# Residual block: gated convolution, gated recurrence, mixing projection and gated feed-forward

A Trainium2 kernel in Tile, and a series of changes to it. Each change is traced through the code, then its result is given.

The kernel normalises 512 rows of width 1024, projects them into a gated depthwise-convolution branch and a gated linear-recurrence branch, mixes the two with a residual, and applies a gated feed-forward and a final norm. The fp32 operands of the weight products are split into a high and a low float32r part, and such a product is, apart from stacked gate rows, three matmuls; the mixing and most feed-forward products use a seven-product block scheme whose quarter sums are made on the chip. Weights stream as a list of chunks: `emit_chunk` loads a `raw` tile, `split_to` writes its parts into an `hl` tile, and `weights` keeps emission four chunks ahead of the matmuls. Elementwise work runs on the vector, scalar and GpSimd engines, and some intermediate sums are parked in DRAM tiles. Dependencies between tile accesses are tracked and turned into waits, while the pools' slot counts limit how many tiles of a tag are live.

## The inputs

The reference program's inputs, by name, type and shape:

~~~text
x: float32 [1, 512, 1024]
norm1_g: float32 [1, 1024]
w_in: float32 [1, 1024, 6656]
b_in: float32 [1, 6656]
conv_dw_w: float32 [1, 31, 1024]
conv_dw_b: float32 [1, 1024]
conv_ln_g: float32 [1, 1024]
conv_ln_b: float32 [1, 1024]
conv_w_out: float32 [1, 1024, 1024]
conv_b_out: float32 [1, 1024]
lru_conv_w: float32 [1, 4, 1280]
lru_conv_b: float32 [1, 1280]
lru_wa: float32 [1, 16, 80, 80]
lru_ba: float32 [1, 1280]
lru_wx: float32 [1, 16, 80, 80]
lru_bx: float32 [1, 1280]
lru_lambda: float32 [1, 1280]
lru_w_out: float32 [1, 1280, 1024]
w_mix_out: float32 [1, 1024, 1024]
norm2_g: float32 [1, 1024]
ffn_w1: float32 [1, 1024, 2816]
ffn_w3: float32 [1, 1024, 2816]
ffn_w2: float32 [1, 2816, 1024]
norm_f_g: float32 [1024]
~~~

## The kernel

This version passes the check below.

~~~python
from contextlib import ExitStack
import concourse.bass as bass
import concourse.tile as tile
from concourse import mybir
from concourse.masks import make_identity
from concourse._compat import with_exitstack
F32 = mybir.dt.float32
F32R = mybir.dt.float32r
AF = mybir.ActivationFunctionType
ALU = mybir.AluOpType
P = 128
T = 512
D = 1024
DC = 1024
DR = 1280
DF = 2816
KC = 31
KL = 4
EPS = 1e-6
LRU_C = 8.0
NH, HB = 16, 80
NT = T // P
ND = D // P
NR = DR // P
NF = DF // P
SLOTS, SHORT, GATES = 59, 5, 6
RAW = 6
HL = 5
AHEAD = 4
WARM = 12
FEW, MANY = 32, 112
LAG = 12
PLAIN, FIRST = 0, (1, 2)
EARLY_SUMS, SUMS_AHEAD = 4, 3
SUMS_AT, SUMS_STEP, SUMS_LAG = 4, 3, 2
ROWS = [
    ("norm1_g", 8), ("b_in", 52), ("conv_dw_b", 8), ("conv_ln_g", 8), ("conv_ln_b", 8),
    ("conv_b_out", 8), ("lru_conv_b", 10), ("lru_ba", 10), ("lru_bx", 10),
    ("lru_lambda", 10), ("norm2_g", 8), ("lru_conv_w", 40),
    ("conv_dw_w", 248),
]
def gate_pieces():
    out = []
    for j in range(5):
        lo, hi = P * j, P * (j + 1)
        heads = range(lo // HB, (hi - 1) // HB + 1)
        main, runs, blocks, at = [], [], [], 0
        for h in heads:
            c0, c1 = max(lo, HB * h), min(hi, HB * (h + 1))
            main.append((c0 - lo, c1 - c0, c0 - lo, c1 - c0, h, c0 - HB * h, c0 - HB * h))
            for r0, r1 in ((HB * h, c0), (c1, HB * (h + 1))):
                if r1 > r0:
                    assert r0 // P == (r1 - 1) // P
                    runs.append((at, r1 - r0, r0 // P, r0 % P))
                    blocks.append((at, r1 - r0, c0 - lo, c1 - c0, h, r0 - HB * h, c0 - HB * h))
                    at += r1 - r0
        assert at == (112 if j % 2 else FEW)
        out.append((main, runs, blocks))
    return out
@with_exitstack
def tile_block(ctx, tc, a, out):
    nc = tc.nc
    pool = lambda name, bufs, **k: ctx.enter_context(tc.tile_pool(name=name, bufs=bufs, **k))
    consts = pool("consts", 1)
    raws = pool("raws", RAW)
    hls = pool("hls", HL)
    psum = pool("psum", 6, space=bass.MemoryType.PSUM)
    psum2 = pool("psum2", 2, space=bass.MemoryType.PSUM)
    def tiles(tag, bufs):
        p_ = pool(tag, bufs)
        return lambda name, dtype=F32: p_.tile([P, T], dtype, tag=tag, name=name)
    longt, shortt, gatet = tiles("long", SLOTS), tiles("short", SHORT), tiles("gate", GATES)
    def pairt(name, dtype=F32R):
        return longt(f"{name}h", dtype), longt(f"{name}l", dtype)
    def bank(name):
        return psum.tile([P, T], F32, tag="mm", name=name)
    def bank2(name):
        return psum2.tile([P, T], F32, tag="cv", name=name)
    vec, act, pe, pool_e = nc.vector, nc.scalar, nc.tensor, nc.gpsimd
    newest = {}
    def sub(eng, o, x, y):
        return eng.tensor_tensor(out=o, in0=x, in1=y, op=ALU.subtract)
    def split_to(h, l, full, eng, copy=act.copy):
        copy(h, full)
        last = sub(eng, l, full, h.bitcast(F32))
        if eng is pool_e:
            newest["sub"] = last.ins
        return h, l
    def split(name, full, eng, p_=None, copy=act.copy):
        p_ = p_ or pairt(name)
        return split_to(*p_, full, eng, copy)
    chunks = []
    held = {}
    emitted = [0]
    def wchunk(key, src, kt, cols, where="hl", lo=pool_e, after=None):
        chunks.append((key, src, kt, cols, where, lo, after))
    def emit_chunk():
        key, src, kt, cols, where, lo, after = chunks[emitted[0]]
        emitted[0] += 1
        n = kt * cols
        if where == "made":
            raw = src()
        else:
            raw = raws.tile([P, 1024], F32, tag="raw", name=f"raw_{key}")
        rv = raw[:, :n]
        if where == "made":
            pass
        elif callable(src):
            src(raw)
        else:
            newest["load"] = nc.sync.dma_start(rv.rearrange("p (k n) -> p k n", k=kt), src).ins
        if where != "long":
            hl = hls.tile([P, 2, 1024], F32R, tag="hl", name=f"hl_{key}")
            h, l = split_to(hl[:, 0, :n], hl[:, 1, :n], rv, lo)
            if after:
                after(rv, h)
            held[key] = (h.rearrange("p (k n) -> p k n", k=kt), l.rearrange("p (k n) -> p k n", k=kt))
        else:
            held[key] = [
                split_to(longt(f"{key}h{i}", F32R), longt(f"{key}l{i}", F32R), rv[:, i * T : (i + 1) * T], lo)
                for i in range(2)
            ]
    def emit_to(n):
        while emitted[0] < min(len(chunks), n):
            emit_chunk()
    def weights(key, ahead=AHEAD):
        i = next(i for i, c in enumerate(chunks) if c[0] == key)
        emit_to(i + 1 + ahead)
        return held.pop(key)
    w_in = a["w_in"][0].rearrange("(k p) n -> p k n", p=P)
    def w_in_chunk(m):
        wchunk(f"in{m}", w_in[:, :, m * P : (m + 1) * P], ND, P)
    GLU, RX, RG, GA, GB = 0, 16, 26, 36, 44
    pieces = gate_pieces()
    gate_view = lambda v: v.rearrange("p (g e n) -> p g e n", g=2, e=2)
    def gate_chunk(j):
        main, runs, blocks = pieces[j % 5]
        def load(raw):
            pool_e.memset(raw[:, :512], 0.0)
            v = gate_view(raw[:, :512])
            for gi, name in enumerate(("lru_wa", "lru_wx")):
                for ei, blk in ((0, main), (1, blocks)):
                    for r, nr, c, ncol, h, hr, hc in blk:
                        nc.sync.dma_start(v[r : r + nr, gi, ei, c : c + ncol], a[name][0, h + 8 * (j // 5), hr : hr + nr, hc : hc + ncol])
        def below(rv, h):
            if j % 5 % 2 == 0:
                x, y_ = (gate_view(v)[:, :, 1, :] for v in (rv, h))
                vec.tensor_copy(y_[FEW : 2 * FEW], x[:FEW])
                sub(pool_e, y_[2 * FEW : 3 * FEW], x[:FEW], y_[:FEW].bitcast(F32))
        wchunk(f"gate{j}", load, 1, 512, after=below)
    ORDER = """u0 u1 rx0 rx1 gb0 rx2 u2 g0 rx3 gb1 g1 u3 rx4 g2 gb2 r0 r1 u4 g3 rx5 rg0 g4 rx6 rg1 u5 r2 r3 g5 rx7
        gb3 rg2 rx8 g6 rg3 u6 r4 r5 g7 rx9 gb4 rg4 u7 g8 r6 r7 rg5 gb5 g9 rg6 gb6 r8 r9 rg7 gb7 ga0 rg8 ga1 rg9
        ga2 ga3 ga4 ga5 ga6 ga7""".split()
    ORDER = [(t.rstrip("0123456789"), int(t.lstrip("abcdefghijklmnopqrstuvwxyz"))) for t in ORDER]
    for kind, j in ORDER:
        if kind == "g":
            gate_chunk(j)
        elif kind == "u":
            w_in_chunk(GLU + j)
            w_in_chunk(GLU + 8 + j)
        elif kind != "r":
            w_in_chunk({"rx": RX, "rg": RG, "gb": GB, "ga": GA}[kind] + j)
    lru_out = a["lru_w_out"][0].rearrange("(k p) n -> p k n", p=P)
    for j in range(8):
        for hf in range(2):
            wchunk(f"lo{j}_{hf}", lru_out[:, 5 * hf : 5 * hf + 5, j * P : (j + 1) * P], 5, P, lo=vec)
    conv_out = a["conv_w_out"][0].rearrange("(k p) n -> p k n", p=P)
    for j in [0, 4, 1, 5, 2, 6, 3, 7]:
        wchunk(f"co{j}", conv_out[:, :, j * P : (j + 1) * P], ND, P, lo=vec)
    dram = ctx.enter_context(tc.tile_pool(name="dram", bufs=1, space=bass.MemoryType.DRAM))
    class Quartered:
        def __init__(self, name, w, kh, lo, parts=()):
            self.name, self.w, self.kh = name, w, kh
            self.parts = {n: [None] * kh for n in parts}
            kept = [n for n in ("t2", "t1", "t4", "t3") if n not in parts]
            self.sums = [dram.tile([P, len(kept) * T], F32, tag=f"{name}s_{k}", name=f"{name}s_{k}") for k in range(kh)]
            self.at = {}
            def quarter(n, k):
                if n[0] == "t":
                    return self.sums_at(n, k)
                i, h = int(n[1]) - 1, int(n[2]) - 1
                return w[:, k + kh * i, h * T : (h + 1) * T]
            def chunk(key, of):
                def load(raw_t):
                    for i, q in enumerate(of):
                        nc.sync.dma_start(raw_t[:, i * T : (i + 1) * T], quarter(*q))
                for i, q in enumerate(of):
                    self.at[q] = (f"{name}{key}", i)
                wchunk(f"{name}{key}", load, len(of), T, lo=lo)
            for p_ in (("b11", "t1", "b21"), ("t2", "t3", "b22"), ("t4",)):
                p_ = [n for n in p_ if n not in parts]
                for k in range(kh):
                    if len(p_) % 2 and k % 2 == 0:
                        chunk(f"{p_[-1]}_{k}", [(p_[-1], i) for i in (k, k + 1) if i < kh])
                    if len(p_) > 1:
                        chunk(f"{p_[0]}_{k}", [(n, k) for n in p_[:2]])
        def sums_at(self, n, k, c0=0, c1=T):
            at = T * [n_ for n_ in ("t2", "t1", "t4", "t3") if n_ not in self.parts].index(n)
            return self.sums[k][:, at + c0 : at + c1]
        def order(self):
            return [j for k in range(self.kh) for j in (k, k + self.kh)]
        def get(self, k, *names, ahead=AHEAD):
            out = []
            for n in names:
                if n in self.parts:
                    out.append(self.parts[n][k])
                    continue
                key, i = self.at[n, k]
                if key not in self.loaded:
                    self.loaded[key] = weights(key, ahead)
                h, l = self.loaded[key]
                out.append((h[:, i, :], l[:, i, :]))
            return out
        loaded = {}
        def make_sums(self, k):
            q = [raws.tile([P, 1024], F32, tag="raw", name=f"{self.name}ws{k}_{i}") for i in range(2)]
            for i, v in enumerate(q):
                nc.sync.dma_start(v, self.w[:, k + self.kh * i, :])
            (q11, q12), (q21, q22) = ((v[:, :T], v[:, T:]) for v in q)
            sub(vec, q22, q22, q12)
            sub(vec, q12, q12, q11)
            vec.tensor_tensor(out=q11, in0=q22, in1=q11, op=ALU.add)
            sub(vec, q21, q21, q11)
            for n, v in (("t1", q12), ("t2", q11), ("t3", q22), ("t4", q21)):
                if n in self.parts:
                    self.parts[n][k] = split(f"{self.name}{n}{k}", v, vec)
                else:
                    nc.sync.dma_start(self.sums_at(n, k), v)
    mixq = Quartered("mx", a["w_mix_out"][0].rearrange("(k p) n -> p k n", p=P), ND // 2, vec, ("t1", "t4"))
    w1 = a["ffn_w1"][0].rearrange("(k p) n -> p k n", p=P)
    w3 = a["ffn_w3"][0].rearrange("(k p) n -> p k n", p=P)
    KF = NF // 2
    def f_quarter(n, k, w_, c0, c1):
        c, j = 4 * (int(n[1]) - 1), k + KF * (int(n[2]) - 1)
        return w_[:, c + c0 : c + c1, j * P : (j + 1) * P]
    f_raw = {}
    def f_load(n, k):
        raw = raws.tile([P, 1024], F32, tag="raw", name=f"raw_f{n}_{k}")
        for i, w_ in enumerate((w1, w3)):
            nc.sync.dma_start(raw[:, i * T : (i + 1) * T].rearrange("p (k n) -> p k n", k=4), f_quarter(n, k, w_, 0, 4))
        f_raw[n, k] = raw
        return raw
    def f_sums(k):
        q11, q12, q21, q22 = (f_raw[n, k] for n in ("b11", "b12", "b21", "b22"))
        sub(pool_e, q22, q22, q12)
        sub(pool_e, q12, q12, q11)
        pool_e.tensor_tensor(out=q11, in0=q22, in1=q11, op=ALU.add)
        sub(pool_e, q21, q21, q11)
        for n, v in (("t1", q12), ("t2", q11), ("t3", q22), ("t4", q21)):
            f_raw[n, k] = v
    def f_chunk(n, k):
        def source():
            if n[0] == "t":
                return f_raw[n, k]
            if n == "b22":
                f_load("b12", k)
            return f_load(n, k)
        wchunk(f"f{n}_{k}", source, 8, P, "made", vec, (lambda rv, h: f_sums(k)) if n == "b22" else None)
    def plain_chunks(k):
        for j in (k, k + KF):
            wchunk(f"f1_{j}", w1[:, :, j * P : (j + 1) * P], ND, P, lo=vec)
            wchunk(f"f3_{j}", w3[:, :, j * P : (j + 1) * P], ND, P, lo=vec)
    for k in FIRST:
        f_chunk("b11", k)
        f_chunk("b21", k)
    plain_chunks(PLAIN)
    for k in range(KF):
        if k != PLAIN:
            for n in ("b22", "t2", "t1", "t3", "t4") if k in FIRST else ("b11", "b21", "b22", "t2", "t1", "t3", "t4"):
                f_chunk(n, k)
    outq = Quartered("o", a["ffn_w2"][0].rearrange("(k p) n -> p k n", p=P), NF // 2, vec)
    def make_out_sums():
        todo = [(k, c) for k in range(KF) for c in (0, 256)]
        sums_due = []
        n = 0
        while todo or sums_due:
            if sums_due and n >= sums_due[0][0]:
                sums_due.pop(0)[1]()
            if todo and n >= SUMS_AT and (n - SUMS_AT) % SUMS_STEP == 0:
                k, c = todo.pop(0)
                raw = raws.tile([P, 1024], F32, tag="raw", name=f"ows{k}_{c}")
                with tc.issue_after(newest["load"]):
                    for i in range(2):
                        nc.sync.dma_start(
                            raw[:, 512 * i : 512 * i + 512].rearrange("p (h n) -> p h n", h=2),
                            outq.w[:, k + KF * i, :].rearrange("p (h n) -> p h n", h=2)[:, :, c : c + 256],
                        )
                def sums(raw=raw, k=k, c=c):
                    q11, q12, q21, q22 = (raw[:, 256 * m : 256 * m + 256] for m in range(4))
                    with tc.issue_after(newest["sub"]):
                        sub(pool_e, q22, q22, q12)
                        sub(pool_e, q12, q12, q11)
                        pool_e.tensor_tensor(out=q11, in0=q22, in1=q11, op=ALU.add)
                        sub(pool_e, q21, q21, q11)
                        pool_e.dma_start(
                            outq.sums[k][:, :].rearrange("p (m n) -> p m n", m=4)[:, :, c : c + 256],
                            raw.rearrange("p (m n) -> p m n", m=4),
                        )
                sums_due.append((n + SUMS_LAG, sums))
            n += 1
            yield
    x2_kept = [[dram.tile([P, T], F32, tag=f"x2k{t}{h}", name=f"x2k{t}{h}") for h in range(2)] for t in range(NT)]
    n_rows = sum(n for _, n in ROWS)
    n_first = ROWS[0][1] + ROWS[1][1]
    par = consts.tile([P, n_rows], F32, name="par")
    row_at = lambda c: (0, c) if c < n_first else (1 + (c - n_first) // P, (c - n_first) % P)
    at, col, parts = 0, {}, []
    for name, n in ROWS:
        col[name] = at
        src = a[name]
        src = src.rearrange("l k (c p) -> (l k c) p", p=P) if len(src.shape) == 3 else src.rearrange("l (c p) -> (l c) p", p=P)
        done = 0
        while done < n:
            m = min(n - done, P - row_at(at + done)[1])
            parts.append((at + done, m, src[done : done + m, :]))
            done += m
        at += n
    rowt = [longt(f"rows{b}") for b in range(row_at(n_rows - 1)[0] + 1)]
    def load_rows(i):
        lo, m, src = parts[i]
        b, r = row_at(lo)
        nc.sync.dma_start(rowt[b][r : r + m, :P], src)
    x_nat = a["x"].rearrange("b (t p) d -> p (b t) d", p=P)
    xt = [[longt(f"x{t}{h}") for h in range(2)] for t in range(NT)]
    def load_x(t):
        for h in range(2):
            nc.sync.dma_start(xt[t][h], x_nat[:, t, h * T : (h + 1) * T])
    eps_t = consts.tile([P, 1], F32, name="eps_t")
    vec.memset(eps_t, EPS)
    warm = consts.tile([P, 1], F32, name="warm")
    act.activation(warm, eps_t, AF.Sqrt)
    ident = consts.tile([P, P], F32, name="ident")
    make_identity(nc, ident)
    ones = consts.tile([P, P], F32, name="ones")
    vec.memset(ones, 1.0)
    onesr = consts.tile([P, P], F32R, name="onesr")
    act.copy(onesr, ones)
    wp = bank2("warm")
    for _ in range(WARM):
        pe.matmul(wp[:, :P], ones, ones, start=True, stop=True)
    first = [i for i, (lo, _, _) in enumerate(parts) if lo < n_first]
    load_x(0)
    load_x(1)
    for i in first:
        load_rows(i)
    def rows_turned(c0, c1):
        pt = bank2(f"par_ps{c0}")
        for c in range(c0, c1, P):
            m = min(P, c1 - c)
            pe.transpose(pt[:, c - c0 : c - c0 + m], rowt[row_at(c)[0]][:m, :P], ident[:m, :m])
        vec.tensor_copy(par[:, c0:c1], pt[:, : c1 - c0])
    def pc(name, i):
        return par[:, col[name] + i : col[name] + i + 1]
    def mm3(ps, ws, xs, lo_last=False):
        n = 3 * len(ws)
        i = 0
        three = [((wh, xh), (wh, xl), (wl, xh)) for (wh, wl), (xh, xl) in zip(ws, xs)]
        if lo_last:
            three = [q[:2] for q in three] + [q[2:] for q in three]
        for l, r in (q for qs in three for q in qs):
            pe.matmul(ps, l, r, start=i == 0, stop=i == n - 1)
            i += 1
    def w_tiles(key, kt, ahead=AHEAD):
        h, l = weights(key, ahead)
        return [(h[:, k, :], l[:, k, :]) for k in range(kt)]
    stats = consts.tile([P, 3 * NT, 3], F32, name="stats")
    n_stats = [0]
    def rstd_begin(half, junk):
        i = n_stats[0]
        n_stats[0] += 1
        ss, r = stats[:, i, :2], stats[:, i, 2:3]
        act.activation(junk, half, AF.Square, accum_out=ss[:, 0:1])
        vec.tensor_scalar(out=ss[:, 0:1], in0=ss[:, 0:1], scalar1=1.0 / D, scalar2=EPS, op0=ALU.mult, op1=ALU.add)
        return ss, r
    def rstd_end(begun, half, junk):
        ss, r = begun
        act.activation(junk, half, AF.Square, accum_out=ss[:, 1:2])
        act.activation(r, ss[:, 1:2], AF.Sqrt, scale=1.0 / D, bias=ss[:, 0:1])
        vec.reciprocal(r, r)
        return r
    def rstd_of(halves, junk, between=None):
        begun = rstd_begin(halves[0], junk[0])
        if between:
            between()
        return rstd_end(begun, halves[1], junk[1])
    def turn_half(name, rows, gname, dest, hf, bk, some=range(ND)):
        cs = slice(hf * 256, hf * 256 + 256)
        for c in some:
            ps = bk[c % len(bk)](f"{name}{hf}{c}")
            for t in range(2):
                src = rows[2 * hf + t][c // 4][:, (c % 4) * P : (c % 4 + 1) * P]
                pe.transpose(ps[:, t * P : (t + 1) * P], src, ident)
            g = pc(gname, c)
            h, l = (v[:, cs] for v in dest[c])
            act.activation(h, ps[:, :256], AF.Copy, scale=g)
            last = vec.scalar_tensor_tensor(out=l, in0=ps[:, :256], scalar=g, in1=h.bitcast(F32), op0=ALU.mult, op1=ALU.subtract)
        return last.ins
    def parts_of(pair_tiles, cs=slice(0, T)):
        return [(h[:, cs], l[:, cs]) for h, l in pair_tiles]
    h1p = [pairt(f"h1{c}") for c in range(ND)]
    def norm1_rows(t):
        junk = [shortt(f"n1j{t}{h}") for h in range(2)]
        r = rstd_of(xt[t], junk)
        for h in range(2):
            vec.tensor_scalar(out=xt[t][h], in0=xt[t][h], scalar1=r, scalar2=None, op0=ALU.mult)
    HALVES = [slice(0, 256), slice(256, 512)]
    EARLY = 2
    EARLY_IN = [(GLU + j + 8 * o) for j in range(EARLY) for o in range(2)]
    early = []
    def early_mm(i, hf):
        m = EARLY_IN[i]
        if hf == 0:
            early.append((m, w_tiles(f"in{m}", ND, 0), bank(f"z{m}")))
        _, ws, ps = early[i]
        mm3(ps[:, HALVES[hf]], ws, parts_of(h1p, HALVES[hf]), lo_last=hf == 0)
    ET = mybir.EngineType
    with tc.manual_schedule(engines={ET.PE, ET.Activation, ET.DVE, ET.SP}):
        norm1_rows(0)
        norm1_rows(1)
        rows_turned(0, n_first)
        emit_to(1)
        turn_half("tx", xt, "norm1_g", h1p, 0, [bank, bank, bank, bank2])
        emit_to(2)
        load_x(2)
        load_x(3)
        norm1_rows(2)
        norm1_rows(3)
        emit_to(3)
        for i in range(len(parts)):
            if i not in first:
                load_rows(i)
        early_mm(0, 0)
        early_mm(1, 0)
        turn_half("tx", xt, "norm1_g", h1p, 1, [bank2, bank, bank])
        emit_to(4)
        early_mm(2, 0)
        early_mm(3, 0)
        rows_turned(n_first, n_rows)
        for i in range(4):
            early_mm(i, 1)
    h1 = parts_of(h1p)
    lam = par[:, col["lru_lambda"] : col["lru_lambda"] + NR]
    sm = consts.tile([P, 6, NR], F32, name="sm")
    ab, e, s, s2, po, c4 = (sm[:, i, :] for i in range(6))
    vec.tensor_scalar(out=e, in0=lam, scalar1=-1.0, scalar2=None, op0=ALU.mult)
    vec.tensor_tensor(out=ab, in0=lam, in1=e, op=ALU.max)
    vec.tensor_scalar(out=c4, in0=e, scalar1=0.0, scalar2=None, op0=ALU.max)
    act.activation(e, ab, AF.Exp, scale=-1.0)
    vec.tensor_scalar(out=s, in0=e, scalar1=2.0, scalar2=None, op0=ALU.add)
    vec.reciprocal(s, s)
    vec.tensor_tensor(out=s, in0=s, in1=e, op=ALU.mult)
    vec.tensor_tensor(out=s2, in0=s, in1=s, op=ALU.mult)
    n_terms = 9
    vec.tensor_scalar(out=po, in0=s2, scalar1=1.0 / (2 * n_terms - 1), scalar2=1.0 / (2 * n_terms - 3), op0=ALU.mult, op1=ALU.add)
    for k in range(n_terms - 3, -1, -1):
        vec.tensor_tensor(out=po, in0=po, in1=s2, op=ALU.mult)
        vec.tensor_scalar(out=po, in0=po, scalar1=1.0 / (2 * k + 1), scalar2=None, op0=ALU.add)
    vec.tensor_tensor(out=po, in0=po, in1=s, op=ALU.mult)
    vec.scalar_tensor_tensor(out=c4, in0=po, scalar=2.0, in1=c4, op0=ALU.mult, op1=ALU.add)
    c8 = consts.tile([P, NR], F32, name="c8")
    vec.tensor_scalar(out=c8, in0=c4, scalar1=-LRU_C / 2, scalar2=None, op0=ALU.mult)
    vec.tensor_scalar(out=c4, in0=c4, scalar1=-LRU_C / 4, scalar2=None, op0=ALU.mult)
    bh = consts.tile([P, 2, NR], F32, name="bh")
    for g, name in enumerate(("lru_ba", "lru_bx")):
        vec.tensor_scalar(out=bh[:, g, :], in0=par[:, col[name] : col[name] + NR], scalar1=0.5, scalar2=None, op0=ALU.mult)
    def b_in(m):
        return pc("b_in", m)
    ready = {m: ps for m, _, ps in early}
    def in_mm(m):
        if m in ready:
            return ready.pop(m)
        ws = w_tiles(f"in{m}", ND)
        ps = bank(f"z{m}")
        mm3(ps, ws, h1)
        return ps
    u = []
    un = []
    def dw(c, s):
        return pc("conv_dw_w", (KC - 1 - s) * 8 + c)
    def beside():
        tot = None
        for c0 in range(0, 8, 2):
            while len(u) < c0 + 2:
                yield
            cs = (c0, c0 + 1)
            acc = {}
            for c in cs:
                acc[c] = bank2(f"cv{c}")
                act.activation(acc[c], u[c], AF.Identity, scale=dw(c, 0), bias=pc("conv_dw_b", c))
            for s in range(1, KC):
                for c in cs:
                    vec.scalar_tensor_tensor(out=acc[c][:, s:], in0=u[c][:, : T - s], scalar=dw(c, s), in1=acc[c][:, s:], op0=ALU.mult, op1=ALU.add)
                    yield
            for c in cs:
                act.copy(u[c], acc[c])
                yield
        uc = u
        def column_mean(name, tot, scale):
            ps = bank2(f"{name}p")
            for i, v in enumerate(tot):
                pe.matmul(ps, onesr, v, start=i == 0, stop=i == 1)
            act.activation(ps, ps, AF.Copy, scale=scale)
            return ps
        def pause(n):
            for _ in range(n):
                yield
        tot = longt("lnmt")
        vec.tensor_tensor(out=tot, in0=uc[0], in1=uc[1], op=ALU.add)
        for c in range(2, 8):
            yield
            vec.tensor_tensor(out=tot, in0=tot, in1=uc[c], op=ALU.add)
        tot = split("lnms", tot, vec)
        yield from pause(LAG)
        mean = column_mean("lnm", tot, 1.0 / DC)
        yield
        tot = longt("lnvt")
        for c in range(8):
            sub(vec, uc[c], uc[c], mean)
            q = tot if c == 0 else shortt(f"sq{c}")
            act.activation(q, uc[c], AF.Square)
            yield
            if c:
                vec.tensor_tensor(out=tot, in0=tot, in1=q, op=ALU.add)
                yield
        tot = split("lnvs", tot, vec)
        yield from pause(LAG)
        rs = column_mean("lnv", tot, 1.0 / DC)
        act.activation(rs, rs, AF.Sqrt, bias=eps_t)
        vec.reciprocal(rs, rs)
        yield from pause(5)
        for c in range(8):
            vec.tensor_tensor(out=uc[c], in0=uc[c], in1=rs, op=ALU.mult)
            yield
            act.activation(uc[c], uc[c], AF.Silu, scale=pc("conv_ln_g", c), bias=pc("conv_ln_b", c))
            un.append(split(f"un{c}", uc[c], vec))
            yield
    side = beside()
    def run_beside(n):
        for _ in range(n):
            next(side, None)
    def glu(j):
        pv = in_mm(GLU + j)
        run_beside(6 if j > 1 else 0)
        pg = in_mm(GLU + 8 + j)
        sg = shortt(f"sg{j}")
        act.activation(sg, pg, AF.Sigmoid, bias=b_in(GLU + 8 + j))
        uj = longt(f"u{j}")
        vec.scalar_tensor_tensor(out=uj, in0=pv, scalar=b_in(GLU + j), in1=sg, op0=ALU.add, op1=ALU.mult)
        u.append(uj)
        run_beside(6 if j else 0)
    xb, xbp = [], []
    def rx(j):
        ps = in_mm(RX + j)
        act.activation(ps, ps, AF.Identity, bias=b_in(RX + j))
        o = longt(f"xb{j}")
        lw = lambda s: pc("lru_conv_w", (KL - 1 - s) * NR + j)
        act.activation(o, ps, AF.Identity, scale=lw(0), bias=pc("lru_conv_b", j))
        for s in range(1, KL):
            vec.scalar_tensor_tensor(out=o[:, s:], in0=ps[:, : T - s], scalar=lw(s), in1=o[:, s:], op0=ALU.mult, op1=ALU.add)
        xb.append(o)
        p_ = pairt(f"xb{j}")
        split(f"xb{j}", o, vec, p_)
        xbp.append(p_)
        ext_in(j)
    ext = {}
    def ext_in(i):
        g5, i5 = i - i % 5, i % 5
        for j5 in range(5):
            for at_, nr, tl, r0 in pieces[j5][1]:
                if tl != i5:
                    continue
                key = g5 + j5
                if key not in ext:
                    ext[key] = pairt(f"ext{key}") if j5 % 2 else (longt(f"ext{key}", F32R),)
                src = [v[r0 : r0 + nr, :].bitcast(F32) for v in xbp[i]]
                places = [(0, at_, 0), (1, at_, 1)] if j5 % 2 else [(0, at_ + FEW * k, k % 2) for k in range(3)]
                for d, at0, k in places:
                    nc.sync.dma_start(ext[key][d][at0 : at0 + nr, :].bitcast(F32), src[k])
    hs = xb
    def gates(j):
        hv, lv = (gate_view(v[:, 0, :]) for v in weights(f"gate{j}"))
        j5 = j % 5
        banks = []
        for g in range(2):
            ps = bank(f"g{j}_{g}")
            (wh, oh), (wl, ol) = ((v[:, g, 0, :], v[:, g, 1, :]) for v in (hv, lv))
            xh, xl = xbp[j]
            mms = [(wh, xh), (wh, xl), (wl, xh)]
            if j5 % 2:
                eh, el = ext[j]
                mms += [(l[:MANY], r[:MANY]) for l, r in ((oh, eh), (oh, el), (ol, eh))]
            else:
                mms.append((oh[: 3 * FEW], ext[j][0][: 3 * FEW]))
            for k, (l, r) in enumerate(mms):
                pe.matmul(ps, l, r, start=k == 0, stop=k == len(mms) - 1)
            banks.append(ps)
        r_, i_ = banks
        th = gatet(f"th{j}")
        act.activation(th, r_, AF.Tanh, scale=0.5, bias=bh[:, 0, j : j + 1])
        act.activation(i_, i_, AF.Tanh, scale=0.5, bias=bh[:, 1, j : j + 1])
        A = gatet(f"ea{j}")
        act.activation(A, th, AF.Exp, scale=c8[:, j : j + 1], bias=c8[:, j : j + 1])
        act.activation(r_, th, AF.Tanh, scale=c4[:, j : j + 1], bias=c4[:, j : j + 1])
        vec.scalar_tensor_tensor(out=r_, in0=A, scalar=1.0, in1=r_, op0=ALU.add, op1=ALU.mult)
        vec.scalar_tensor_tensor(out=xb[j], in0=i_, scalar=1.0, in1=xb[j], op0=ALU.add, op1=ALU.mult)
        vec.tensor_scalar(out=A, in0=r_, scalar1=1.0, scalar2=None, op0=ALU.add)
        vec.scalar_tensor_tensor(out=th, in0=A, scalar=1.0, in1=r_, op0=ALU.add, op1=ALU.mult)
        rec[j] = A, th
    rec = {}
    def recur(j):
        A, m2 = rec.pop(j)
        mu = bank(f"mu{j}")
        act.activation(mu, m2, AF.Sqrt, scale=-0.25)
        vec.tensor_tensor(out=mu, in0=xb[j], in1=mu, op=ALU.mult)
        vec.tensor_tensor_scan(xb[j], A, mu, 0.0, op0=ALU.mult, op1=ALU.add)
    sgb, sga = [None] * 8, [None] * 8
    def sig(base, j, dest, name):
        ps = in_mm(base + j)
        dest[j] = longt(f"{name}{j}")
        act.activation(dest[j], ps, AF.Sigmoid, bias=b_in(base + j))
    y = []
    def rg(j):
        ps = in_mm(RG + j)
        act.activation(ps, ps, AF.Gelu_apprx_tanh, bias=b_in(RG + j))
        vec.tensor_tensor(out=ps, in0=hs[j], in1=ps, op=ALU.mult)
        y.append(split(f"y{j}", ps, vec))
    sums_steps = make_out_sums()
    for kind, j in ORDER:
        next(sums_steps, None)
        if kind == "u":
            glu(j)
        elif kind == "rx":
            rx(j)
            run_beside(4)
        elif kind == "g":
            gates(j)
        elif kind == "r":
            recur(j)
        elif kind == "rg":
            rg(j)
            run_beside(6)
        elif kind == "gb":
            sig(GB, j, sgb, "sgb")
            run_beside(6)
        else:
            sig(GA, j, sga, "sga")
            run_beside(8)
    for j in range(8):
        ws = w_tiles(f"lo{j}_0", 5) + w_tiles(f"lo{j}_1", 5)
        ps = bank(f"yb{j}")
        mm3(ps, ws, y)
        vec.tensor_tensor(out=sgb[j], in0=ps, in1=sgb[j], op=ALU.mult)
        run_beside(8)
        next(sums_steps, None)
        if j in (2, 4, 6):
            mixq.make_sums(j // 2 - 1)
    yb = sgb
    run_beside(1000)
    for _ in sums_steps:
        pass
    add = lambda o, x, y: vec.tensor_tensor(out=o, in0=x, in1=y, op=ALU.add)
    LO, HI = HALVES
    class Sevenfold:
        def __init__(self, q):
            self.q, self.uv, self.ops = q, {}, {}
            self.name, self.kh = q.name, q.kh
        def tile(self, j, make):
            k, i = j % self.kh, j // self.kh
            if i == 0:
                self.uv[k] = longt(f"{self.name}u{k}"), longt(f"{self.name}v{k}")
            for dst, cs in zip(self.uv[k], HALVES):
                make(cs, dst[:, HALVES[i]])
            if i and self.name != "o":
                self.pair(k)
        def pair(self, k):
            n = self.name
            if k in self.ops:
                return
            ua, va = self.uv[k]
            u_ = split(f"{n}us{k}", ua, vec)
            s1 = shortt(f"{n}s1{k}")[:, LO]
            add(s1, va[:, LO], va[:, HI])
            sp = longt(f"{n}s1p{k}", F32R)
            split_to(sp[:, LO], sp[:, HI], s1, vec)
            e = (gatet if n == "o" and k < GATES else longt)(f"{n}e{k}")
            sub(vec, e[:, HI], ua[:, LO], va[:, LO])
            sub(vec, va[:, LO], s1, ua[:, LO])
            sub(vec, e[:, LO], ua[:, HI], va[:, LO])
            self.ops[k] = u_, sp, e, va
        def product(self, banks, i, x_, w_, start, stop, again=False):
            (xh, xl), (wh, wl) = x_, w_
            ts = slice(i * P, (i + 1) * P)
            for n, (l_, r_) in enumerate(((xh, wh), (xh, wl), (xl, wh))):
                pe.matmul(banks[i], l_[:, ts], r_, start=start and n == 0, stop=stop and n == 2, skip_group_check=again)
        def run(self, sums, begun, end):
            n, kh, get = self.name, self.kh, self.q.get
            quarter = lambda p_, cs: tuple(v[:, cs] for v in p_)
            plus = lambda t, h, b_: add(sums[t][h], b_, sums[t][h])
            late = []
            r1, r2, r5 = ([bank(f"{n}{r}{i}") for i in range(2)] for r in ("r1", "r2", "r5"))
            for k in range(kh):
                for kk in range(min(kh, k + 1 + SUMS_AHEAD)):
                    self.pair(kk)
                wb21, wb11, wt1 = get(k, "b21", "b11", "t1")
                u_, sp, e, va = self.ops[k]
                todo = [(r1, quarter(u_, LO), wb11), (r2, quarter(u_, HI), wb21), (r5, (sp[:, LO], sp[:, HI]), wt1)]
                ends = k == kh - 1
                order = [(r, i) for i in range(2) for r in (0, 1)] + [(2, 0), (2, 1)] if ends else [(r, i) for r in range(3) for i in range(2)]
                for r, i in order:
                    self.product(todo[r][0], i, *todo[r][1:], k == 0, ends)
                    if ends and r == 1:
                        plus(i, 0, r1[i])
                        plus(i, 0, r2[i])
                late.append((split(f"{n}eb{k}", e, vec), split(f"{n}vb{k}", va, vec)))
                if k == 0:
                    begun()
            r2, r7 = [bank(f"{n}r3{i}") for i in range(2)], [bank2(f"{n}r7{i}") for i in range(2)]
            def second(k, wb22, wt2, wt3):
                e, va = late[k]
                todo = [(r7, quarter(e, HI), wt3), (r1, quarter(va, LO), wt2), (r2, quarter(e, LO), wb22)]
                ends = k == kh - 1
                order = [(r, i) for i in range(2) for r in (1, 2)] + [(0, 0), (0, 1)] if ends else [(r, i) for r in range(3) for i in range(2)]
                for r, i in order:
                    self.product(todo[r][0], i, *todo[r][1:], r != 1 and k == 0, ends, r == 1)
            def third(i, ks):
                for k in ks:
                    self.product(r1, i, quarter(late[k][1], HI), *get(k, "t4"), False, k == kh - 1, True)
            for k in range(kh - 1):
                second(k, *get(k, "b22", "t2", "t3"))
                if k == 0:
                    for i in range(2):
                        plus(i, 1, r5[i])
                        plus(2 + i, 1, r5[i])
            act.activation(warm, late[-1][1][0][:, :1].bitcast(F32), AF.Sqrt, scale=0.0, bias=eps_t)
            last = get(kh - 1, "b22", "t2", "t3", ahead=AHEAD - 1)
            end(lambda: second(kh - 1, *last), plus, r1, r2, r7, third)
    m7 = Sevenfold(mixq)
    for n, j in enumerate(mixq.order()):
        ws = w_tiles(f"co{j}", ND)
        ps = bank(f"ya{j}")
        mm3(ps, ws, un)
        o = sga[j]
        vec.scalar_tensor_tensor(out=o, in0=ps, scalar=pc("conv_b_out", j), in1=o, op0=ALU.add, op1=ALU.mult)
        m7.tile(j, lambda cs, dst: add(dst, o[:, cs], yb[j][:, cs]))
        if n == 0:
            mixq.make_sums(3)
    x2 = [[longt(f"x2{t}{h}") for h in range(2)] for t in range(NT)]
    for t in range(NT):
        for h in range(2):
            nc.sync.dma_start(x2[t][h], x_nat[:, t, h * T : (h + 1) * T])
    h2p = [pairt(f"h2{c}") for c in range(ND)]
    xs = []
    def mix_end(second, plus, r1, r2, r7, third):
        sc = [[longt(f"xs{t}{h}") for h in range(2)] for t in range(NT)]
        xs.extend(sc)
        begun = [rstd_begin(x2[t][0], sc[t][0]) for t in range(2)]
        def scaled(t, h):
            r = rstd_end(begun[t], x2[t][h], sc[t][h])
            for i in range(2):
                vec.tensor_scalar(out=sc[t][i], in0=x2[t][i], scalar1=r, scalar2=None, op0=ALU.mult)
                nc.sync.dma_start(x2_kept[t][i][:, :], x2[t][i])
        with tc.manual_schedule(engines={ET.PE, ET.Activation, ET.DVE}):
            second()
            plus(0, 1, r1[0])
            plus(0, 1, r2[0])
            plus(2, 1, r1[0])
            plus(1, 1, r1[1])
            plus(1, 1, r2[1])
            plus(3, 1, r1[1])
            for t in range(2):
                scaled(t, 1)
            for i in range(2):
                third(i, range(2))
            for q in range(2):
                turn_half("th", xs, "norm2_g", h2p, 0, [bank], range(4 * q, 4 * q + 4))
                for i in range(2):
                    third(i, [2 + q])
            for i in range(2):
                plus(2 + i, 1, r7[i])
                plus(2 + i, 0, r7[i])
            begun.extend(rstd_begin(x2[t][1], sc[t][1]) for t in (2, 3))
            emit_to(emitted[0] + 1)
            for i in range(2):
                plus(2 + i, 0, r1[i])
            for t in (2, 3):
                scaled(t, 0)
    m7.run(x2, lambda: None, mix_end)
    o7 = Sevenfold(outq)
    def ffn_out(j, p1, p3):
        s_ = shortt(f"si{j}")
        act.activation(s_, p1, AF.Silu)
        o7.tile(j, lambda cs, dst: vec.tensor_tensor(out=dst, in0=s_[:, cs], in1=p3[:, cs], op=ALU.mult))
    def f_product(ps, k, x_, w_, again=False, ahead=AHEAD):
        h, l = weights(f"f{w_}_{k}", ahead)
        for i in range(2):
            for c, (xh, xl) in enumerate(x_):
                for m, (lw, rx_) in enumerate(((h, xh), (h, xl), (l, xh))):
                    pe.matmul(
                        ps[:, HALVES[i]], lw[:, 4 * i + c, :], rx_, start=not (again or i or c or m),
                        stop=bool(i and c == 3 and m == 2), skip_group_check=True,
                    )
    first = {}
    for k in FIRST:
        first[k] = bank(f"fr1_{k}"), bank(f"fr2_{k}")
        for i, (ps, w_) in enumerate(zip(first[k], ("b11", "b21"))):
            f_product(ps, k, parts_of(h2p[4 * i : 4 * i + 4], HALVES[0]), w_, ahead=0)
    turned = turn_half("th", xs, "norm2_g", h2p, 1, [bank2])
    h2 = parts_of(h2p)
    with tc.issue_after(turned):
        emit_to(emitted[0] + 3)
    f_in = {n: [] for n in ("a11", "a12", "a22", "s1", "s2", "s3", "s4")}
    def f_inputs():
        for k in range(4):
            a1, a2 = [longt(f"hf{c}") for c in (k, k + 4)]
            for v, c in ((a1, k), (a2, k + 4)):
                pool_e.tensor_tensor(out=v, in0=h2p[c][0].bitcast(F32), in1=h2p[c][1].bitcast(F32), op=ALU.add)
            g = [longt(f"hs{k}_{i}") for i in range(2)]
            s1, s2, s3, s4 = (v[:, cs] for v in g for cs in HALVES)
            add(s1, a1[:, HI], a2[:, HI])
            sub(vec, s2, s1, a1[:, LO])
            sub(vec, s3, a1[:, LO], a1[:, HI])
            sub(vec, s4, a2[:, LO], s2)
            s12, s34 = [split(f"hs{k}_{i}", v, vec) for i, v in enumerate(g)]
            for n, p_, cs in (
                ("a11", h2p[k], LO), ("a12", h2p[k + 4], LO), ("a22", h2p[k + 4], HI),
                ("s1", s12, LO), ("s2", s12, HI), ("s3", s34, LO), ("s4", s34, HI),
            ):
                f_in[n].append(tuple(v[:, cs] for v in p_))
    with tc.issue_after(turned):
        f_inputs()
    def begun(k, r1, r2):
        c11 = shortt(f"c11_{k}")
        act.copy(c11, r1)
        add(c11, r2, c11)
        u_, v_ = o7.uv[k] = longt(f"ou{k}"), longt(f"ov{k}")
        f_out(c11, u_[:, LO])
    def f_out(c, dst):
        act.activation(c[:, LO], c[:, LO], AF.Silu)
        vec.tensor_tensor(out=dst, in0=c[:, LO], in1=c[:, HI], op=ALU.mult)
    for k in FIRST:
        begun(k, *first[k])
    for j in (PLAIN, PLAIN + KF):
        p1, p3 = bank(f"f1_{j}"), bank(f"f3_{j}")
        mm3(p1, w_tiles(f"f1_{j}", ND), h2)
        mm3(p3, w_tiles(f"f3_{j}", ND), h2)
        ffn_out(j, p1, p3)
    def ffn_seven(k):
        def product(ps, x_, w_, again=False):
            f_product(ps, k, f_in[x_], w_, again)
        if k in FIRST:
            r1 = first[k][0]
        else:
            r1, r2 = bank(f"fr1_{k}"), bank2(f"fr2_{k}")
            product(r1, "a11", "b11")
            product(r2, "a12", "b21")
            begun(k, r1, r2)
        u_, v_ = o7.uv[k]
        r3, r5, r7 = bank(f"fr3_{k}"), bank2(f"fr5_{k}"), bank(f"fr7_{k}")
        product(r3, "s4", "b22")
        product(r1, "s2", "t2", True)
        q = shortt(f"q_{k}")
        act.copy(q, r1)
        product(r5, "s1", "t1")
        add(q, r5, q)
        c12 = shortt(f"c12_{k}")
        add(c12, r3, q)
        f_out(c12, u_[:, HI])
        product(r7, "s3", "t3")
        c21 = shortt(f"c21_{k}")
        act.copy(c21, r7)
        add(q, r7, q)
        f_out(q, v_[:, HI])
        product(r1, "a22", "t4", True)
        add(c21, r1, c21)
        f_out(c21, v_[:, LO])
    for k in range(KF):
        if k != PLAIN:
            ffn_seven(k)
        if k < EARLY_SUMS:
            o7.pair(k)
    x2 = [[longt(f"x2b{t}{h}") for h in range(2)] for t in range(NT)]
    gf = pairt("gf", F32)
    o_nat = out.rearrange("b (t p) d -> p (b t) d", p=P)
    def loads():
        for t in range(NT):
            for h in range(2):
                nc.sync.dma_start(x2[t][h], x2_kept[t][h][:, :])
        for h in range(2):
            nc.sync.dma_start(gf[h], a["norm_f_g"][h * T : (h + 1) * T].partition_broadcast(P))
    def finish(t, rest=None):
        h = 1 if rest else 0
        o = [shortt(f"of{t}{i}") for i in range(2)]
        def scaled(i):
            vec.tensor_tensor(out=o[i], in0=x2[t][i], in1=gf[i], op=ALU.mult)
        def between():
            scaled(h)
            if rest:
                rest()
            scaled(1 - h)
        r = rstd_of([x2[t][h], x2[t][1 - h]], [bank(f"jk{t}{i}") for i in range(2)], between)
        vec.tensor_scalar(out=o[1 - h], in0=o[1 - h], scalar1=r, scalar2=None, op0=ALU.mult)
        if t == 2:
            vec.tensor_scalar(out=o[h], in0=o[h], scalar1=r, scalar2=None, op0=ALU.mult)
        else:
            act.activation(o[h], o[h], AF.Copy, scale=r)
        for i in (1 - h, h):
            nc.sync.dma_start(o_nat[:, t, i * T : (i + 1) * T], o[i])
    def out_end(second, plus, r1, r2, r7, third):
        kh, hold = outq.kh, 3
        second()
        for i in range(2):
            plus(i, 1, r1[i])
            plus(i, 1, r2[i])
            plus(2 + i, 1, r1[i])
        for i in range(2):
            finish(i)
        for i in range(2):
            for h in (1, 0):
                plus(2 + i, h, r7[i])
        for k in range(kh - hold):
            for i in range(2):
                third(i, [k])
        for k in range(kh - hold, kh):
            outq.get(k, "t4")
        for i in range(2):
            def rest():
                third(i, range(kh - hold, kh))
                plus(2 + i, 0, r1[i])
            finish(2 + i, rest)
    o7.run(x2, loads, out_end)
_INS = [
    "x", "norm1_g", "w_in", "b_in", "conv_dw_w", "conv_dw_b", "conv_ln_g", "conv_ln_b",
    "conv_w_out", "conv_b_out", "lru_conv_w", "lru_conv_b", "lru_wa", "lru_ba", "lru_wx",
    "lru_bx", "lru_lambda", "lru_w_out", "w_mix_out", "norm2_g", "ffn_w1", "ffn_w3", "ffn_w2",
    "norm_f_g",
]
_OUTS = [((1, T, D), "float32")]
def kernel(**inputs):
    import numpy as _np
    import concourse.bacc as _bacc
    import concourse.tile as _tile
    from concourse import mybir as _mybir
    from concourse.bass_utils import run_bass_kernel_spmd as _run
    nc = _bacc.Bacc("TRN2", target_bir_lowering=False, num_devices=1)
    arrays, args = {}, {}
    for name in _INS:
        arr = _np.ascontiguousarray(inputs[name])
        arrays[f"in_{name}_dram"] = arr
        args[name] = nc.dram_tensor(f"in_{name}_dram", arr.shape, _mybir.dt.from_np(arr.dtype), kind="ExternalInput").ap()
    outs = [
        nc.dram_tensor(f"out_{i}_dram", shape, _mybir.dt.from_np(_np.dtype(dtype)), kind="ExternalOutput").ap()
        for i, (shape, dtype) in enumerate(_OUTS)
    ]
    with _tile.TileContext(nc) as tc:
        tile_block(tc, args, outs[0])
    r = _run(nc, [arrays], core_ids=[0])
    return r.results[0]["out_0_dram"]
~~~

## The check

Each version is built for the chip and then run in the instruction-level simulator with its race detector on. The run must end, and the outputs must be finite and agree with the reference within bounds. A version can fail by a data race (a PSUM bank conflict among them), a semaphore race, a deadlock, NaN or inf, wrong values, a read of memory that it has not written, or a refusal by the build. The simulator fills memory that was never written with NaN and refuses most reads of bytes that still belong to an earlier tile. Tile gives a tile its slot at its first write; tiles of one tag take their slots in the order in which the code first writes them, while other ready work may be reordered; a deadlock over slots is found when the kernel is built.

## Change 1, to the kernel above

~~~diff
--- before.py
+++ after.py
@@ -24,7 +24,7 @@
 NR = DR // P
 NF = DF // P
 SLOTS, SHORT, GATES = 59, 5, 6
-RAW = 6
+RAW = 4
 HL = 5
 AHEAD = 4
 WARM = 12
@@ -64,6 +64,7 @@
     consts = pool("consts", 1)
     raws = pool("raws", RAW)
     hls = pool("hls", HL)
+    wsums = pool("wsums", 2)
     psum = pool("psum", 6, space=bass.MemoryType.PSUM)
     psum2 = pool("psum2", 2, space=bass.MemoryType.PSUM)
     def tiles(tag, bufs):
@@ -132,16 +133,22 @@
         wchunk(f"in{m}", w_in[:, :, m * P : (m + 1) * P], ND, P)
     GLU, RX, RG, GA, GB = 0, 16, 26, 36, 44
     pieces = gate_pieces()
+    dram = ctx.enter_context(tc.tile_pool(name="dram", bufs=1, space=bass.MemoryType.DRAM))
+    both = dram.tile([DR, 2 * HB], F32, tag="both", name="both")
+    gate_rows = both.rearrange("r (g n) -> r g n", g=2)
+    def load_gates():
+        for gi, name in enumerate(("lru_wa", "lru_wx")):
+            nc.sync.dma_start(gate_rows[:, gi, :], a[name][0].rearrange("h r n -> (h r) n"))
     gate_view = lambda v: v.rearrange("p (g e n) -> p g e n", g=2, e=2)
     def gate_chunk(j):
         main, runs, blocks = pieces[j % 5]
         def load(raw):
             pool_e.memset(raw[:, :512], 0.0)
             v = gate_view(raw[:, :512])
-            for gi, name in enumerate(("lru_wa", "lru_wx")):
-                for ei, blk in ((0, main), (1, blocks)):
-                    for r, nr, c, ncol, h, hr, hc in blk:
-                        nc.sync.dma_start(v[r : r + nr, gi, ei, c : c + ncol], a[name][0, h + 8 * (j // 5), hr : hr + nr, hc : hc + ncol])
+            for ei, blk in ((0, main), (1, blocks)):
+                for r, nr, c, ncol, h, hr, hc in blk:
+                    at_ = HB * (h + 8 * (j // 5)) + hr
+                    nc.sync.dma_start(v[r : r + nr, :, ei, c : c + ncol], gate_rows[at_ : at_ + nr, :, hc : hc + ncol])
         def below(rv, h):
             if j % 5 % 2 == 0:
                 x, y_ = (gate_view(v)[:, :, 1, :] for v in (rv, h))
@@ -252,9 +259,11 @@
         def source():
             if n[0] == "t":
                 return f_raw[n, k]
+            raw = f_load(n, k)
             if n == "b22":
-                f_load("b12", k)
-            return f_load(n, k)
+                for m in ("b12", "b11", "b21") if k in FIRST else ("b12",):
+                    f_load(m, k)
+            return raw
         wchunk(f"f{n}_{k}", source, 8, P, "made", vec, (lambda rv, h: f_sums(k)) if n == "b22" else None)
     def plain_chunks(k):
         for j in (k, k + KF):
@@ -278,7 +287,7 @@
                 sums_due.pop(0)[1]()
             if todo and n >= SUMS_AT and (n - SUMS_AT) % SUMS_STEP == 0:
                 k, c = todo.pop(0)
-                raw = raws.tile([P, 1024], F32, tag="raw", name=f"ows{k}_{c}")
+                raw = wsums.tile([P, 1024], F32, tag="wsum", name=f"ows{k}_{c}")
                 with tc.issue_after(newest["load"]):
                     for i in range(2):
                         nc.sync.dma_start(
@@ -429,6 +438,7 @@
         for i in range(len(parts)):
             if i not in first:
                 load_rows(i)
+        load_gates()
         early_mm(0, 0)
         early_mm(1, 0)
         turn_half("tx", xt, "norm1_g", h1p, 1, [bank2, bank, bank])
~~~

The change cuts `raws` to four slots, moves the `ows` tiles to a new two-slot pool `wsums`, stages the gate weights through the DRAM tile `both`, and reloads `b11` and `b21` for `FIRST` beside `b22`. Two things are to be checked: whether four `raw` slots cover every set of quarters that `f_sums` needs at once, and whether each gate chunk reads `gate_rows` only after `load_gates` has written the matching elements.

The first `b11` and `b21` tiles of k = 1 and 2 are read only by their own `split_to`, because the `b22` chunk stores fresh tiles under the same `f_raw` keys. Each slot returns after that split, and the four `plain_chunks` loads hold one slot each. The `b22` chunk then holds `b22`, `b12`, `b11` and `b21`; `f_sums` works on them in place, and the `t2`, `t1`, `t3`, `t4` chunks read them before the next load in the code. For k of 3 and above the same four quarters are live. The set is four tiles for `RAW = 4`; `make_sums` needs two, and `ows` tiles no longer compete.

`load_gates()` is written when three chunks have been emitted; `gate0` is the eleventh. The Trainium skill's DMA page says a queue does not order a dependent DMA, but a completion wait does. `both` is a pool tile, so its reads are tracked and wait for both writes. Row `HB * (h + 8 * (j // 5)) + hr` matches "h r n -> (h r) n" at 80 rows a head, so every block is the intended one.

Verdict: it passes the check.

Result: the version passed the check.

## Change 2, on top of change 1

~~~diff
--- before.py
+++ after.py
@@ -174,7 +174,6 @@
     conv_out = a["conv_w_out"][0].rearrange("(k p) n -> p k n", p=P)
     for j in [0, 4, 1, 5, 2, 6, 3, 7]:
         wchunk(f"co{j}", conv_out[:, :, j * P : (j + 1) * P], ND, P, lo=vec)
-    dram = ctx.enter_context(tc.tile_pool(name="dram", bufs=1, space=bass.MemoryType.DRAM))
     class Quartered:
         def __init__(self, name, w, kh, lo, parts=()):
             self.name, self.w, self.kh = name, w, kh
@@ -242,7 +241,8 @@
         return w_[:, c + c0 : c + c1, j * P : (j + 1) * P]
     f_raw = {}
     def f_load(n, k):
-        raw = raws.tile([P, 1024], F32, tag="raw", name=f"raw_f{n}_{k}")
+        p_, tag = (wsums, "wsum") if n == "b12" else (raws, "raw")
+        raw = p_.tile([P, 1024], F32, tag=tag, name=f"raw_f{n}_{k}")
         for i, w_ in enumerate((w1, w3)):
             nc.sync.dma_start(raw[:, i * T : (i + 1) * T].rearrange("p (k n) -> p k n", k=4), f_quarter(n, k, w_, 0, 4))
         f_raw[n, k] = raw
@@ -259,11 +259,9 @@
         def source():
             if n[0] == "t":
                 return f_raw[n, k]
-            raw = f_load(n, k)
             if n == "b22":
-                for m in ("b12", "b11", "b21") if k in FIRST else ("b12",):
-                    f_load(m, k)
-            return raw
+                f_load("b12", k)
+            return f_load(n, k)
         wchunk(f"f{n}_{k}", source, 8, P, "made", vec, (lambda rv, h: f_sums(k)) if n == "b22" else None)
     def plain_chunks(k):
         for j in (k, k + KF):
~~~

The change places the `b12` quarters in `wsums`, drops the reload of `b11` and `b21` for `FIRST` so that `f_sums` uses the tiles first loaded, and removes the second `dram` pool. Two things are to be checked: whether the `b12` tiles find `wsum` slots released by the `ows` tiles, and whether the `raw` tiles that `FIRST` keeps for `f_sums` leave a slot for the loads of `plain_chunks`.

An `ows` tile is written at steps 4, 7, up to 67, and its `sums` call two steps later ends in `pool_e.dma_start`. All 22 are read out by step 69, in the `lo` loop, so both `wsum` slots come free for `b12`. Those of k = 1 and k = 2 take them, since their loads need no `raw` slot and ready work may be reordered. Each is released only after `f_sums(k)` and the `t1` chunk, so `b12` of k = 3 waits for that.

In `raws`, `b11` and `b21` of k = 1 and 2 now stay in `f_raw` for `f_sums`, which fills four of four slots. `f1_0` is the next `raw` tile and waits. The first release needs the `t2` chunk of k = 1, hence `f_sums(1)`, hence `b22` of k = 1, a `raw` tile written after `f1_0`, `f3_0`, `f1_11` and `f3_11`. It has no slot, so `f_sums(1)` never starts.

Therefore `f1_0` waits on itself through `b22`, the two `b12` tiles are never released, and `b12` of k = 3 is stuck behind them.

Verdict: it deadlocks.

Result: the version deadlocked.

~~~text
DeadlockException: Deadlock detected!
Tile raw_fb12_3_5015 (needed by I-5016, InstDMACopy from kernel.py::247) is waiting for a slot of tag 'wsum' of pool 'wsums' (bufs=2); all of that tag's slots are held by raw_fb12_1_4599, raw_fb12_2_4772.
Tile raw_f1_0_4491 (needed by I-4492, InstDMACopy from kernel.py::112) is waiting for a slot of tag 'raw' of pool 'raws' (bufs=4); all of that tag's slots are held by raw_fb11_1_4149, raw_fb11_2_4179, raw_fb21_1_4173, raw_fb21_2_4328.
If the tiles on a line above must be live at the same time, raise bufs= for their tag or give some of them another tag.
  line 962, in kernel: with _tile.TileContext(nc) as tc:
~~~

## Change 3, on top of change 1

~~~diff
--- before.py
+++ after.py
@@ -145,10 +145,10 @@
         def load(raw):
             pool_e.memset(raw[:, :512], 0.0)
             v = gate_view(raw[:, :512])
-            for ei, blk in ((0, main), (1, blocks)):
-                for r, nr, c, ncol, h, hr, hc in blk:
-                    at_ = HB * (h + 8 * (j // 5)) + hr
-                    nc.sync.dma_start(v[r : r + nr, :, ei, c : c + ncol], gate_rows[at_ : at_ + nr, :, hc : hc + ncol])
+            for gi, name in enumerate(("lru_wa", "lru_wx")):
+                for ei, blk in ((0, main), (1, blocks)):
+                    for r, nr, c, ncol, h, hr, hc in blk:
+                        nc.sync.dma_start(v[r : r + nr, gi, ei, c : c + ncol], a[name][0, h + 8 * (j // 5), hr : hr + nr, hc : hc + ncol])
         def below(rv, h):
             if j % 5 % 2 == 0:
                 x, y_ = (gate_view(v)[:, :, 1, :] for v in (rv, h))
@@ -174,7 +174,6 @@
     conv_out = a["conv_w_out"][0].rearrange("(k p) n -> p k n", p=P)
     for j in [0, 4, 1, 5, 2, 6, 3, 7]:
         wchunk(f"co{j}", conv_out[:, :, j * P : (j + 1) * P], ND, P, lo=vec)
-    dram = ctx.enter_context(tc.tile_pool(name="dram", bufs=1, space=bass.MemoryType.DRAM))
     class Quartered:
         def __init__(self, name, w, kh, lo, parts=()):
             self.name, self.w, self.kh = name, w, kh
@@ -287,7 +286,7 @@
                 sums_due.pop(0)[1]()
             if todo and n >= SUMS_AT and (n - SUMS_AT) % SUMS_STEP == 0:
                 k, c = todo.pop(0)
-                raw = wsums.tile([P, 1024], F32, tag="wsum", name=f"ows{k}_{c}")
+                raw = raws.tile([P, 1024], F32, tag="raw", name=f"ows{k}_{c}")
                 with tc.issue_after(newest["load"]):
                     for i in range(2):
                         nc.sync.dma_start(
~~~

The change loads the gate blocks straight from `lru_wa` and `lru_wx` again, returns the `ows` tiles to `raws`, which keeps four slots, and removes the second `dram` pool. Two things are to be checked: whether an `ows` tile held until its `sums` call leaves enough `raw` slots for the weight chunks and `make_sums`, and whether the direct loads fill every gate block that the staged copy filled.

`make_out_sums` writes an `ows` tile every `SUMS_STEP = 3` steps and calls `sums` after `SUMS_LAG = 2`, so one is open at a time. A weight chunk's `raw` is read by `split_to` and `below` within its own `emit_chunk`, which costs one more slot. `make_sums` holds two. The fullest point is `j` = 4 of the `lo` loop, where the tile of step 67 is open beside `make_sums(1)`: three of four slots. The `sums` work is queued behind `newest["sub"]`, a subtraction already written, so it waits on nothing later. After step 69 no `ows` tile remains, and each feed-forward set, `b22`, `b12`, `b11`, `b21`, takes exactly four.

The `memset` clears 512 columns, then for each `gi`, `ei` and block a DMA fills `nr` rows by `ncol` columns from head `h + 8 * (j // 5)`. The staged row `HB * (h + 8 * (j // 5)) + hr` named the same elements, with `:` covering both `gi`. `both` is still written but not read, and the `dram` pool opened above it serves `sums` and `x2_kept` under separate tags.

Verdict: it passes the check.

Result: the version passed the check.

## Change 4, on top of change 1

~~~diff
--- before.py
+++ after.py
@@ -174,7 +174,6 @@
     conv_out = a["conv_w_out"][0].rearrange("(k p) n -> p k n", p=P)
     for j in [0, 4, 1, 5, 2, 6, 3, 7]:
         wchunk(f"co{j}", conv_out[:, :, j * P : (j + 1) * P], ND, P, lo=vec)
-    dram = ctx.enter_context(tc.tile_pool(name="dram", bufs=1, space=bass.MemoryType.DRAM))
     class Quartered:
         def __init__(self, name, w, kh, lo, parts=()):
             self.name, self.w, self.kh = name, w, kh
@@ -242,7 +241,8 @@
         return w_[:, c + c0 : c + c1, j * P : (j + 1) * P]
     f_raw = {}
     def f_load(n, k):
-        raw = raws.tile([P, 1024], F32, tag="raw", name=f"raw_f{n}_{k}")
+        p_, tag = (wsums, "wsum") if n == "b12" else (raws, "raw")
+        raw = p_.tile([P, 1024], F32, tag=tag, name=f"raw_f{n}_{k}")
         for i, w_ in enumerate((w1, w3)):
             nc.sync.dma_start(raw[:, i * T : (i + 1) * T].rearrange("p (k n) -> p k n", k=4), f_quarter(n, k, w_, 0, 4))
         f_raw[n, k] = raw
~~~

The change takes the `b12` quarters from `wsums` instead of `raws`, keeps the reload of `b11` and `b21` for `FIRST`, and removes the second `dram` pool. Two things are to be checked: whether each `b12` tile gets a `wsum` slot that an `ows` tile or an earlier `b12` has released, and whether the `sums` tiles of `Quartered` are validly allocated from the `dram` pool opened earlier.

The last `ows` tile is written at step 67 and drained by the `pool_e.dma_start` of its `sums` call at step 69, in the `lo` loop. The feed-forward chunks stand behind 16 `lo`, 8 `co` and 10 `mx` chunks, so every `ows` tile is finished in code order before the first `b12`. A `b12` tile is loaded inside the `b22` chunk of its k, read by `f_sums`, and last read by the `t1` chunk. The next `b22` chunk comes after this k's `t4`. One of two `wsum` slots is therefore in use at a time, and `raws` holds `b22`, `b11` and `b21`, three of four. The earlier `b11` and `b21` tiles of `FIRST` end with their own splits.

The remaining `dram = ctx.enter_context(...)` line stands after `pieces = gate_pieces()`, ahead of `mixq`, `outq` and `x2_kept`, and `ctx` keeps the pool open to the end of `tile_block`. Its tags are `both`, `mxs_0` to `mxs_3`, `os_0` to `os_10` and eight `x2k` tags. All differ.

Verdict: it passes the check.

Result: the version passed the check.

## Change 5, on top of change 4

~~~diff
--- before.py
+++ after.py
@@ -241,7 +241,7 @@
         return w_[:, c + c0 : c + c1, j * P : (j + 1) * P]
     f_raw = {}
     def f_load(n, k):
-        p_, tag = (wsums, "wsum") if n == "b12" else (raws, "raw")
+        p_, tag = (wsums, "wsum") if n in ("b12", "b22") else (raws, "raw")
         raw = p_.tile([P, 1024], F32, tag=tag, name=f"raw_f{n}_{k}")
         for i, w_ in enumerate((w1, w3)):
             nc.sync.dma_start(raw[:, i * T : (i + 1) * T].rearrange("p (k n) -> p k n", k=4), f_quarter(n, k, w_, 0, 4))
~~~

The change takes the `b22` quarters as well as the `b12` quarters from `wsums`, whose two slots also serve the `ows` tiles. Two things are to be checked: whether both `wsum` slots are released by the `t3` and `t1` chunks of one `k` without waiting on the next `b22` load, and whether every `ows` tile has its last reader ahead of the first `b22` load.

Inside a `b22` chunk `source` loads `b22`, then `b12`, and these take the two `wsum` slots. `f_sums` leaves `t3` in the `b22` tile and `t1` in the `b12` tile, so the `t3` and `t1` chunks are the last readers. Those chunks need an `hl` slot. The feed-forward uses its chunks in list order, and emission runs `AHEAD = 4` chunks before the matmuls, so at most four earlier `hl` tiles are live beside the new one, which is `HL = 5`, and the matmuls that free older ones precede in the code. The next `b22` chunk follows this k's `t4`. Both slots come back without it, and `b11` and `b21` occupy two of the four `raw` slots.

The `ows` tiles are written at steps 4 to 67 and each is read last by the `pool_e.dma_start` of its `sums` call, two steps later. The last call is at step 69, at `j` = 5 of the `lo` loop. Emission in that loop reaches four chunks past `lo7_1`, which are `co` chunks; the `mx` chunks still lie between. Every `ows` reader is thus written before the first `b22` load and depends on none of them.

Verdict: it passes the check.

Result: the version passed the check.

## Change 6, to the kernel above

~~~diff
--- before.py
+++ after.py
@@ -252,9 +252,11 @@
         def source():
             if n[0] == "t":
                 return f_raw[n, k]
+            raw = f_load(n, k)
             if n == "b22":
-                f_load("b12", k)
-            return f_load(n, k)
+                for m in ("b12", "b11", "b21") if k in FIRST else ("b12",):
+                    f_load(m, k)
+            return raw
         wchunk(f"f{n}_{k}", source, 8, P, "made", vec, (lambda rv, h: f_sums(k)) if n == "b22" else None)
     def plain_chunks(k):
         for j in (k, k + KF):
~~~

The change makes `source` load `b22` before `b12` and, for `k` in `FIRST`, load `b11` and `b21` again into new `raw` tiles, with `RAW` still 6. Two things are to be checked: whether `f_sums` finds in `f_raw` four tiles holding the right quarters, and whether the six `raw` slots admit the four loads in the order in which they are now written.

`f_load` stores its tile with `f_raw[n, k] = raw`. For k = 1 and 2 the `b22` chunk calls it for `b22`, `b12`, `b11` and `b21`, so all four keys name tiles freshly loaded through `f_quarter`. For other k, `b11` and `b21` come from their own chunks and the other two from this one. `return raw` hands back the `b22` tile, so the chunk splits the right quarter, and `f_sums` runs as `after`, once that split has been written. The tiles it combines are therefore the four quarters of the same k.

The first `b11` and `b21` tiles of `FIRST` are now read only by their own splits and release their slots there. In code order the feed-forward never holds more than the four tiles of one k, since `t2`, `t1`, `t3` and `t4` read them before the next load. The earlier peak is one `ows` tile beside two of `make_sums`, three. Slots are taken in code order, and at most three other tiles are still needed by later code, so with `RAW = 6` the oldest pending load gets a slot once the readers before it are done, and the four loads complete.

Verdict: it passes the check.

Result: the version passed the check.
